# A change to a kernel

A Trainium2 kernel in Tile for eight cores. Each change is traced through the code before it is run; then its result is given, and at the end why.

## The inputs

From the reference program:

~~~python
D_MODEL = 1024
BATCH = 1
SEQ = 256
DEPTH = 2
D_RNN = D_MODEL
RG_HEADS = 4
RG_BLOCK = D_RNN // RG_HEADS
RG_CONV_WIDTH = 4
RG_C = 8.0
D_CONV = D_MODEL
CONV_KERNEL = 31
D_FF = D_MODEL * 7 // 2
N_EXPERTS = 8
TOP_K = 2
D_FF_EXPERT = D_MODEL * 7 // 2
RMS_EPS = 1e-6
LN_EPS = 1e-5
kernel_name = "hybrid_rglru_conformer_moe_trunk"
_drawn_inputs = setup_float32
def setup_float32(seed: int = 0) -> dict:
    key = jax.random.key(0)
    ks = jax.random.split(key, 32)
    f32 = jnp.float32
    n_even = (DEPTH + 1) // 2
    n_odd = DEPTH // 2
    def nrm(k, shape, fan_in):
        return jax.random.normal(k, shape, f32) * (fan_in ** -0.5)
    def small(k, shape, scale=0.02):
        return jax.random.normal(k, shape, f32) * scale
    u = jax.random.uniform(ks[11], (n_even, D_RNN), f32, minval=0.9, maxval=0.999)
    rec_lambda = jnp.log(u) - jnp.log1p(-u)
    return {
        "x": jax.random.normal(ks[0], (BATCH, SEQ, D_MODEL), f32),
        "norm_mix": 1.0 + small(ks[1], (DEPTH, D_MODEL)),
        "norm_ffn": 1.0 + small(ks[2], (DEPTH, D_MODEL)),
        "norm_out": 1.0 + small(ks[3], (D_MODEL,)),
        "rec_w_in": nrm(ks[4], (n_even, D_MODEL, 2 * D_RNN), D_MODEL),
        "rec_conv_w": nrm(ks[5], (n_even, RG_CONV_WIDTH, D_RNN), RG_CONV_WIDTH),
        "rec_conv_b": small(ks[6], (n_even, D_RNN)),
        "rec_gate_a_w": nrm(ks[7], (n_even, RG_HEADS, RG_BLOCK, RG_BLOCK), RG_BLOCK),
        "rec_gate_a_b": small(ks[8], (n_even, RG_HEADS, RG_BLOCK)),
        "rec_gate_x_w": nrm(ks[9], (n_even, RG_HEADS, RG_BLOCK, RG_BLOCK), RG_BLOCK),
        "rec_gate_x_b": small(ks[10], (n_even, RG_HEADS, RG_BLOCK)),
        "rec_lambda": rec_lambda,
        "rec_w_out": nrm(ks[12], (n_even, D_RNN, D_MODEL), D_RNN),
        "ffn_w_gate_up": nrm(ks[13], (n_even, D_MODEL, 2 * D_FF), D_MODEL),
        "ffn_w_down": nrm(ks[14], (n_even, D_FF, D_MODEL), D_FF),
        "cnv_w_pw1": nrm(ks[15], (n_odd, D_MODEL, 2 * D_CONV), D_MODEL),
        "cnv_b_pw1": small(ks[16], (n_odd, 2 * D_CONV)),
        "cnv_dw_w": nrm(ks[17], (n_odd, CONV_KERNEL, D_CONV), CONV_KERNEL),
        "cnv_dw_b": small(ks[18], (n_odd, D_CONV)),
        "cnv_ln_g": 1.0 + small(ks[19], (n_odd, D_CONV)),
        "cnv_ln_b": small(ks[20], (n_odd, D_CONV)),
        "cnv_w_pw2": nrm(ks[21], (n_odd, D_CONV, D_MODEL), D_CONV),
        "cnv_b_pw2": small(ks[22], (n_odd, D_MODEL)),
        "moe_router": nrm(ks[23], (n_odd, D_MODEL, N_EXPERTS), D_MODEL),
        "moe_w_gate_up": nrm(ks[24], (n_odd, N_EXPERTS, D_MODEL, 2 * D_FF_EXPERT), D_MODEL),
        "moe_w_down": nrm(ks[25], (n_odd, N_EXPERTS, D_FF_EXPERT, D_MODEL), D_FF_EXPERT),
    }
def setup_float32(seed=0):
    import zlib
    import numpy as np
    out = dict(_drawn_inputs(seed))
    spreads = {}
    factors = {'norm_out': 27.07,
     'rec_gate_a_b': 8.0,
     'rec_gate_x_b': 8.0,
     'cnv_ln_b': 2.967,
     'cnv_b_pw1': 3.46,
     'cnv_dw_b': 2.718,
     'cnv_ln_g': 2.818}
    for name, (base, spread) in spreads.items():
        noise = np.random.default_rng([zlib.crc32(name.encode()), seed]).standard_normal(out[name].shape)
        drawn = base * np.exp(spread * noise) if base else spread * noise
        out[name] = __import__('jax').numpy.asarray(drawn.astype(out[name].dtype))
    for name, factor in factors.items():
        out[name] = (out[name] * factor).astype(out[name].dtype)
    return out
def setup_inputs():
    return {k: jnp.asarray(v).astype(jnp.bfloat16) for k, v in setup_float32(0).items()}
~~~

## The kernel

This version passes the check below.

~~~python
import concourse.bass as bass
import concourse.tile as tile
from concourse import mybir, masks
BF = mybir.dt.bfloat16
FH = mybir.dt.float16
F32 = mybir.dt.float32
U32 = mybir.dt.uint32
I32 = mybir.dt.int32
A = mybir.AluOpType
ACT = mybir.ActivationFunctionType
ET = mybir.EngineType
PSUM = bass.MemoryType.PSUM
EIGHT = ("core_a", "core_b", "hbm")
HEAD = ("core_a", "core_b")
GROUPS = [list(range(8))]
P = 128
T = 256
CAP = 128
CAPS = (80, 96, 112, 128)
FE = 3584
RMS_EPS = 1e-6
LN_EPS = 1e-5
def input_shard_spec():
    return {
        "rec_gate_a_w": (None, HEAD, None, "hbm"),
        "rec_gate_x_w": (None, HEAD, None, "hbm"),
        "rec_gate_a_b": (None, HEAD, "hbm"),
        "rec_gate_x_b": (None, HEAD, "hbm"),
        "rec_conv_w": (None, None, HEAD),
        "rec_conv_b": (None, HEAD),
        "rec_lambda": (None, EIGHT),
        "rec_w_out": (None, None, EIGHT),
        "ffn_w_down": (None, EIGHT, None),
        "cnv_dw_w": (None, None, EIGHT),
        "cnv_dw_b": (None, EIGHT),
        "moe_w_gate_up": (None, EIGHT, None, None),
        "moe_w_down": (None, EIGHT, None, None),
    }
def kernel(tc, ins, outs):
    with tc.manual_schedule(engines={ET.PE, ET.DVE, ET.Activation, ET.Pool, ET.SP}):
        body(tc, ins, outs)
def body(tc, ins, outs):
    nc = tc.nc
    out = outs[0]
    V, G, S, PE, SP = nc.vector, nc.gpsimd, nc.scalar, nc.tensor, nc.sync
    def exchange(dst, src, repeat=None, rearrange=None):
        with tc.collective(replica_groups=GROUPS, shared_outs=[dst], sems=1) as cc:
            (recv,) = cc.sems
            inc = cc.remote_dma_broadcast_einops(dst, src, remote_sem=recv, repeat=repeat, rearrange=rearrange)
            cc.wait_inc(recv, inc, acquire=[dst])
    def exchange_stats(dst, src, sdst, ssrc):
        with tc.collective(replica_groups=GROUPS, shared_outs=[dst, sdst], sems=2) as cc:
            r0, r1 = cc.sems
            i0 = cc.remote_dma_broadcast_einops(dst, src, remote_sem=r0, repeat="R p f -> S p R f")
            i1 = cc.remote_dma_broadcast_einops(sdst, ssrc(), remote_sem=r1, repeat="R p f -> S p R f")
            cc.wait_inc(r0, i0, acquire=[dst])
            cc.wait_inc(r1, i1, acquire=[sdst])
    def load(out, in_, after=None):
        d = SP.dma_start(out=out, in_=in_)
        if after is not None:
            tc.add_manual_dep(d.ins, after.ins.name, mybir.DependencyInfo(mybir.DependencyClass.Sync, mybir.DependencyReason.DATA), reason="pace")
        return d
    with (
        tc.tile_pool(name="persist", bufs=1) as pool,
        tc.tile_pool(name="work", bufs=1) as work,
        tc.tile_pool(name="region", bufs=1) as region,
        tc.tile_pool(name="psum", bufs=1, space=PSUM) as psum,
    ):
        def ps(tag, dt=F32, n=512):
            return psum.tile([P, n], dt, name="ps_" + tag, tag=tag)
        def at(offset, shape, dt, name):
            return region.tile(shape, dt, name=name, tag=name, offset=offset)
        def slot(tag, shape, dt, name):
            return work.tile(shape, dt, name=name, tag=tag)
        xs = slot("slot0", [P, 2, 1024], BF, "xs")
        for k in range(2):
            load(xs[:, k, :], ins["x"][0, k * P:(k + 1) * P, :])
        pid = nc.partition_id()
        own = pid % 2
        rown = at(72704, [16, P], BF, "rown")
        rowa = at(72704 + 256, [13, P], BF, "rowa")
        S.dma_start(out=rown[:], in_=ins["norm_mix"].rearrange("l (k p) -> (l k) p", p=P))
        ident = work.tile([P, P], BF, name="ident")
        masks.make_identity(nc, ident[:])
        for i in range(2):
            G.dma_start(out=rowa[4 * i:4 * i + 4, :], in_=ins["rec_conv_w"][0][:, i * P:i * P + P])
        G.dma_start(out=rowa[8:10, :], in_=ins["rec_conv_b"][0].rearrange("(k p) -> k p", p=P))
        G.dma_start(out=rowa[10:11, :], in_=ins["rec_gate_a_b"][0])
        G.dma_start(out=rowa[11:12, :], in_=ins["rec_gate_x_b"][0])
        G.dma_start(out=rowa[12:13, :], in_=ins["rec_lambda"][:, :])
        rowb = at(72704 + 512, [82, P], BF, "rowb")
        w_in = ins["rec_w_in"][0].rearrange("(k p) n -> p k n", p=P)
        wx = at(0, [P, 8, T], BF, "wx")
        load(wx[:], w_in[:, :, bass.ds((pid // 2) * T + 1024, T)])
        wy = at(4096, [P, 8, P], BF, "wy")
        load(wy[:], w_in[:, :, bass.ds(pid * P, P)])
        gw = at(22528, [P, 2, 2, P], BF, "gw")
        for g, nm in enumerate(("rec_gate_a_w", "rec_gate_x_w")):
            load(gw[:, g], ins[nm][0, 0].rearrange("(k p) n -> p k n", p=P))
        xo = at(23552, [P, 2, P], BF, "xo")
        load(xo[:], ins["x"][0].rearrange("(k p) n -> p k n", p=P)[:, :, bass.ds(pid * P, P)])
        wout = at(20480, [P, 8, P], BF, "wout")
        load(wout[:], ins["rec_w_out"][0].rearrange("(k p) n -> p k n", p=P))
        fgu = at(6144, [P, 8, 7, P], BF, "fgu")
        fsrc = ins["ffn_w_gate_up"][0].rearrange("(k p) n -> p k n", p=P)
        for h in range(2):
            load(fgu[:, :, 3 * h:3 * h + 3, :].rearrange("p k i n -> p k (i n)"), fsrc[:, :, bass.ds(pid * 448 + FE * h, 384)])
        for h in range(2):
            load(fgu[:, :, 6, 64 * h:64 * h + 64], fsrc[:, :, bass.ds(pid * 448 + FE * h + 384, 64)])
        rt = work.tile([P, 8, 8], BF, name="rt")
        load(rt[:], ins["moe_router"][0].rearrange("(k p) e -> p k e", p=P))
        load(rowb[0:2, :], ins["cnv_b_pw1"][0].rearrange("(h n) -> h n", h=2)[:, bass.ds(pid * P, P)])
        fdn = at(40960, [P, 4, 1024], BF, "fdn")
        load(fdn[:, 0:3, :], ins["ffn_w_down"][0, 0:384, :].rearrange("(k p) n -> p k n", p=P))
        onesb = work.tile([P, P], BF, name="onesb")
        V.memset(onesb[:], 1.0)
        onesf = work.tile([P, P], F32, name="onesf")
        V.memset(onesf[:], 1.0)
        pw = ps("f")
        for _ in range(11):
            PE.matmul(pw[:, 0:P], lhsT=onesb[:], rhs=onesb[:], start=True, stop=True)
        mhalf = work.tile([P, 2], F32, name="mhalf")
        V.memset(mhalf[:], -0.5)
        identh = work.tile([P, P], FH, name="identh")
        V.tensor_copy(identh[:], ident[:])
        identf = work.tile([P, P], F32, name="identf")
        V.tensor_copy(identf[:], ident[:])
        ident4 = at(24064, [P, P], BF, "ident4")
        V.tensor_scalar(ident4[:], ident[:], 4.0, None, A.mult)
        upper = work.tile([P, P], BF, name="upper")
        G.affine_select(out=upper[:], in_=onesb[:], pattern=[[1, P]], compare_op=A.is_gt, fill=0.0, base=0, channel_multiplier=-1)
        iota = work.tile([P, CAP], FH, name="iota")
        G.iota(iota[:], [[1, CAP]], base=0, channel_multiplier=0, allow_small_or_imprecise_dtypes=True)
        G.dma_start(out=rowb[2:33, :], in_=ins["cnv_dw_w"][0])
        G.dma_start(out=rowb[33:34, :], in_=ins["cnv_dw_b"][:, :])
        G.dma_start(out=rowb[34:50, :], in_=ins["norm_ffn"].rearrange("l (k p) -> (l k) p", p=P))
        for i, nm in enumerate(("cnv_ln_g", "cnv_ln_b", "cnv_b_pw2")):
            G.dma_start(out=rowb[50 + 8 * i:58 + 8 * i, :], in_=ins[nm][0].rearrange("(k p) -> k p", p=P))
        limits = work.tile([1, 4], F32, name="limits")
        for i, c in enumerate(CAPS):
            V.memset(limits[:, i:i + 1], float(c))
        invh = work.tile([P, P], FH, name="invh")
        V.memset(invh[:], 1.0 / 1024)
        invb = work.tile([P, P], BF, name="invb")
        V.memset(invb[:], 1.0 / 1024)
        fill = work.tile([P, T], BF, name="fill")
        V.memset(fill[:], 0.5)
        def warm(n, src=None, tag="f"):
            pw = ps(tag)
            src = fill[:] if src is None else src
            for _ in range(n):
                PE.matmul(pw[:, 0:T], lhsT=onesb[:] if src.dtype == BF else identh[:], rhs=src, start=True, stop=True)
        def rstd(dst, src, n, eps):
            V.tensor_scalar(dst, src, 1.0 / n, eps, A.mult, A.add)
            np_, w = dst.shape
            G.tensor_tensor(dst, dst, mhalf[:np_, :w], A.pow)
        def spread(r2, name, o=None):
            dd = slot("dd", [P, 2, P], F32, "dd")
            pb = ps("m")
            for t in range(2):
                V.tensor_scalar(dd[:, t, :], identf[:], r2[:, t:t + 1], None, A.mult)
            for t in range(2):
                PE.matmul(pb[:, t * P:t * P + P], lhsT=onesf[:], rhs=dd[:, t, :], start=True, stop=True)
            if o is None:
                return pb
            rb = at(o, [P, T], F32, "rb" + name)
            S.copy(rb[:], pb[:, 0:T])
            return rb
        veca = work.tile([P, 29], F32, name="veca")
        pv = ps("y0", BF, 1024)
        ss = work.tile([P, 2], F32, name="ss")
        rs = work.tile([P, 2], F32, name="rs")
        col = work.tile([P, 12], F32, name="col")
        junk = slot("slot4", [P, 2, 1024], BF, "junk")
        for t in range(2):
            S.activation(junk[:, t, :], xs[:, t, :], ACT.Square, accum_out=ss[:, t:t + 1])
        xT = slot("slot3", [P, 8, T], FH, "xT")
        pxs = [ps("g", BF, 1024), ps("u", BF, 1024)]
        for t in range(2):
            for k in range(8):
                PE.transpose(pxs[k // 4][:, (k % 4) * T + t * P:(k % 4) * T + t * P + P], xs[:, t, k * P:k * P + P], ident[:])
            if t == 0:
                PE.transpose(pv[:, 0:16], rown[:], ident[:16, :16])
                V.tensor_copy(veca[:, 13:29], pv[:, 0:16])
                for _ in range(4):
                    PE.matmul(pw[:, 0:P], lhsT=onesb[:], rhs=onesb[:], start=True, stop=True)
        pv1 = ps("y1", BF, 1024)
        PE.transpose(pv1[:, 0:13], rowa[:], ident[:13, :13])
        def gain(k):
            src = pxs[k // 4][:, (k % 4) * T:(k % 4) * T + T]
            if k % 3 == 2:
                S.activation(xT[:, k, :], src, ACT.Copy, scale=veca[:, 13 + k:14 + k])
            else:
                V.tensor_scalar(xT[:, k, :], src, veca[:, 13 + k:14 + k], None, A.mult)
        for k in range(8):
            gain(k)
            if k == 1:
                rstd(rs[:], ss[:], 1024, RMS_EPS)
        V.tensor_copy(veca[:, 0:13], pv1[:, 0:13])
        V.scalar_tensor_tensor(col[:, 0:1], veca[:, 12:13], -1.0, veca[:, 12:13], A.mult, A.min)
        dgr = at(38912, [P, 8, P], BF, "dgr")
        for i in range(4, 8):
            G.tensor_scalar(dgr[:, i, :], ident[:], veca[:, i:i + 1], None, A.mult)
        px0, px1, py = ps("g2"), ps("u2"), ps("y1")
        warm(2)
        for k in range(8):
            PE.matmul(px0[:, 0:T], lhsT=wx[:, k, 0:P], rhs=xT[:, k, :], start=(k == 0), stop=(k == 7))
            PE.matmul(px1[:, 0:T], lhsT=wx[:, k, P:T], rhs=xT[:, k, :], start=(k == 0), stop=(k == 7))
        rb0 = spread(rs, "x")
        for k in range(8):
            PE.matmul(py[:, 0:T], lhsT=wy[:, k, :], rhs=xT[:, k, :], start=(k == 0), stop=(k == 7))
        for i in range(4):
            V.tensor_scalar(dgr[:, i, :], ident[:], veca[:, i:i + 1], None, A.mult)
        xpad = at(24576, [P, 2, T + 3], FH, "xpad")
        V.memset(xpad[:, :, 0:3], 0.0)
        rbs = at(65536, [P, T], F32, "rbs")
        S.copy(rbs[:], rb0[:, 0:T])
        S.activation(col[:, 1:2], col[:, 0:1], ACT.Exp)
        S.activation(col[:, 2:3], col[:, 1:2], ACT.Ln, bias=1.0)
        S.activation(col[:, 11:12], col[:, 0:1], ACT.Exp)
        V.tensor_tensor(xpad[:, 0, 3:], px0[:, 0:T], rbs[:], A.mult)
        V.tensor_tensor(xpad[:, 1, 3:], px1[:, 0:T], rbs[:], A.mult)
        V.tensor_scalar(col[:, 3:4], veca[:, 12:13], -1.0, 0.0, A.mult, A.max)
        V.tensor_scalar(col[:, 8:10], veca[:, 10:12], 0.5, None, A.mult)
        yv = at(27680, [P, T], F32, "yv")
        V.tensor_tensor(yv[:], py[:, 0:T], rbs[:], A.mult)
        y2 = at(28704, [P, T], F32, "y2")
        pc = [ps("g"), ps("y0")]
        for h in range(2):
            for j in range(4):
                PE.matmul(pc[h][:, 0:T], lhsT=dgr[:, 4 * h + j, :], rhs=xpad[:, h, j:j + T], start=(j == 0), stop=(j == 3))
        xc = at(25632, [P, 2, T], FH, "xc")
        V.tensor_scalar(xc[:, 0, :], pc[0][:, 0:T], veca[:, 8:9], None, A.add)
        S.activation(xc[:, 1, :], pc[1][:, 0:T], ACT.Identity, bias=veca[:, 9:10])
        S.activation(y2[:], yv[:], ACT.Square)
        pgr, pgi = ps("u"), ps("g2")
        for g, dst in ((0, pgr), (1, pgi)):
            for k in range(2):
                PE.matmul(dst[:, 0:T], lhsT=gw[:, g, k, :], rhs=xc[:, k, :], start=(k == 0), stop=(k == 1))
        V.tensor_tensor(col[:, 4:5], col[:, 2:3], col[:, 3:4], A.add)
        V.tensor_scalar(col[:, 6:7], col[:, 4:5], -8.0, None, A.mult)
        V.tensor_scalar(y2[:], y2[:], 0.044715, 1.0, A.mult, A.add)
        V.tensor_tensor(y2[:], y2[:], yv[:], A.mult)
        ty = at(29728, [P, T], F32, "ty")
        tr = at(30752, [P, 2, T], F32, "tr")
        S.activation(tr[:, 0, :], pgr[:, 0:T], ACT.Tanh, scale=0.5, bias=col[:, 8:9])
        a2 = at(33824, [P, T], F32, "a2")
        S.activation(a2[:], tr[:, 0, :], ACT.Exp, scale=col[:, 6:7], bias=col[:, 6:7])
        S.activation(tr[:, 1, :], pgi[:, 0:T], ACT.Tanh, scale=0.5, bias=col[:, 9:10])
        S.activation(ty[:], y2[:], ACT.Tanh, scale=0.7978845608028654)
        xcf = at(26656, [P, T], F32, "xcf")
        V.tensor_copy(xcf[:], xc[:, bass.ds(own, 1), :].rearrange("p o t -> p (o t)"))
        u = at(35872, [P, T], F32, "u")
        V.scalar_tensor_tensor(u[:], tr[:, 1, :], 1.0, xcf[:], A.add, A.mult)
        ge2 = at(37920, [P, T], F32, "ge2")
        V.scalar_tensor_tensor(ge2[:], ty[:], 1.0, yv[:], A.add, A.mult)
        mu = at(34848, [P, T], F32, "mu")
        S.activation(mu[:], a2[:], ACT.Sqrt, scale=-1.0, bias=1.0)
        av = at(32800, [P, T], F32, "av")
        S.activation(av[:], a2[:], ACT.Sqrt)
        V.tensor_tensor(u[:], u[:], mu[:], A.mult)
        hs = at(36896, [P, T], F32, "hs")
        V.tensor_tensor_scan(hs[:], av[:], u[:], 0.0, A.mult, A.add)
        yh = at(64512, [P, T], FH, "yh")
        V.tensor_tensor(yh[:], hs[:], ge2[:], A.mult)
        S.activation(col[:, 7:8], col[:, 0:1], ACT.Silu)
        yg = slot("slot2", [P, 8, T], FH, "yg")
        exchange(yg[:], yh[:], repeat="R p f -> S p R f")
        vecb = work.tile([P, 74], F32, name="vecb")
        pv2 = ps("m", BF, 1024)
        warm(20)
        PE.transpose(pv2[:, 0:74], rowb[0:74, :], ident[:74, :74])
        V.tensor_copy(vecb[:], pv2[:, 0:74])
        hg = work.tile([P, 1], F32, name="hg")
        V.tensor_scalar(hg[:], vecb[:, 1:2], 0.5, None, A.mult)
        dgc = at(49152, [P, 31, P], BF, "dgc")
        def taps(a, b):
            for j in range(a, b):
                m = V.tensor_scalar(dgc[:, j, :], ident[:], vecb[:, 2 + j:3 + j], 0.5, A.mult, A.mult)
            return m
        m_p1 = taps(0, 3)
        taps(3, 11)
        wh = work.tile([P, 7], F32, name="wh")
        V.tensor_scalar(wh[:], vecb[:, 26:33], 0.5, None, A.mult)
        warm(12, yh[:])
        ph = ps("m")
        for t in range(2):
            PE.matmul(ph[:, t * P:t * P + P], lhsT=xo[:, t, :], rhs=ident4[:], start=(t == 0), stop=False)
        for k in range(8):
            PE.matmul(ph[:, 0:T], lhsT=wout[:, k, :], rhs=yg[:, k, :], start=False, stop=(k == 7))
        h1b = at(65536 + 6720, [P, T], FH, "h1b")
        S.activation(h1b[:], ph[:, 0:T], ACT.Copy, scale=0.25)
        h1g = slot("slot0", [P, 8, T], FH, "h1g")
        sg1 = work.tile([P, 8, 2], F32, name="sg1")
        sg2 = work.tile([P, 8, 2], F32, name="sg2")
        pace = []
        def token_squares(src, name):
            def make():
                sq = at(66560 if name == "1" else 67584, [P, T], BF, "sq" + name)
                S.activation(sq[:], src, ACT.Square)
                pst = ps("y0")
                for t in range(2):
                    PE.matmul(pst[:, t:t + 1], lhsT=sq[:, t * P:t * P + P], rhs=onesb[:, 0:1], start=True, stop=True)
                st = work.tile([P, 2], F32, name="st" + name)
                pace.append(V.tensor_copy(st[:], pst[:, 0:2]))
                return st[:]
            return make
        exchange_stats(h1g[:], h1b[:], sg1[:], token_squares(h1b[:], "1"))
        pw1 = at(57344, [P, 2, 8, P], BF, "pw1")
        psrc = ins["cnv_w_pw1"][0].rearrange("(k p) n -> p k n", p=P)
        load(pw1[:, 0], psrc[:, :, bass.ds(pid * P, P)], after=m_p1)
        load(pw1[:, 1], psrc[:, :, bass.ds(pid * P + 1024, P)])
        taps(11, 24)
        warm(14, h1b[:])
        def token_rstd(sg, name):
            r2 = work.tile([P, 2], F32, name="r2" + name)
            V.tensor_reduce(r2[:], sg[:].rearrange("p r t -> p t r"), mybir.AxisListType.X, A.add)
            rstd(r2[:], r2[:], 1024, RMS_EPS)
            return r2
        hn = slot("slot3", [P, 8, T], FH, "hn")
        for k in range(8):
            V.tensor_scalar(hn[:, k, :], h1g[:, k, :], vecb[:, 34 + k:35 + k], None, A.mult)
        r1 = token_rstd(sg1, "a")
        gsrc = ins["moe_w_gate_up"][0, 0].rearrange("(k p) (h n) -> p k h n", p=P, h=2)
        dsrc = ins["moe_w_down"][0, 0].rearrange("(k p) n -> p k n", p=P)
        gu = [None] * 7
        wd = [None] * 7
        bulk = []
        for b in range(7):
            bulk += [("g", b, 0, 0), ("g", b, 1, 0), ("g", b, 0, 1), ("g", b, 1, 1)]
            if b:
                bulk += [("d", b - 1, 0, 0), ("d", b - 1, 0, 1)]
        bulk += [("d", 6, 0, 0), ("d", 6, 0, 1)]
        def load_bulk(n, after=None):
            for _ in range(n):
                kind, b, h, q = bulk.pop(0)
                if kind == "g":
                    if gu[b] is None:
                        gu[b] = pool.tile([P, 8, 2, 512], BF, name="gu%d" % b) if b < 6 else at(0, [P, 8, 2, 512], BF, "gu6")
                    load(gu[b][:, 4 * q:4 * q + 4, h, :], gsrc[:, 4 * q:4 * q + 4, h, b * 512:b * 512 + 512], after)
                else:
                    if wd[b] is None:
                        wd[b] = at((24576, 32768, 40960, 49152, 57344, 65536, 16384)[b], [P, 4, 1024], BF, "wd%d" % b)
                    load(wd[b][:, 2 * q:2 * q + 2, :], dsrc[:, 4 * b + 2 * q:4 * b + 2 * q + 2, :], after)
                after = None
        load(fdn[0:64, 3, :], ins["ffn_w_down"][0, 384:448, :], after=pace[0])
        g4 = at(22528, [4, 2, T], BF, "g4")
        load(g4[:, 0, :], ins["norm_ffn"][1].rearrange("(j f) -> j f", j=4))
        load(g4[:, 1, :], ins["norm_out"].rearrange("(j f) -> j f", j=4))
        load_bulk(8)
        pf = [ps("g"), ps("g2"), ps("u"), ps("u2")]
        for i in range(4):
            for k in range(8):
                if i < 3:
                    for h in range(2):
                        PE.matmul(pf[i][:, h * T:h * T + T], lhsT=fgu[:, k, 3 * h + i, :], rhs=hn[:, k, :],
                                  start=(k == 0 and h == 0), stop=(k == 7 and h == 1))
                else:
                    PE.matmul(pf[3][:, 0:T], lhsT=fgu[:, k, 6, :], rhs=hn[:, k, :], start=(k == 0), stop=(k == 7))
            if i == 0:
                rb1 = spread(r1, "a", 65536)
        actf = at(61440, [P, 4, T], FH, "actf")
        gs = slot("slot5", [P, 4, T], F32, "gs")
        us = slot("slot2", [P, 4, T], F32, "us")
        for i in range(4):
            m = P if i < 3 else 64
            V.tensor_tensor(gs[0:m, i, :], pf[i][0:m, 0:T], rb1[0:m, :], A.mult)
            S.activation(gs[0:m, i, :], gs[0:m, i, :], ACT.Silu)
            usl = pf[i][:, T:2 * T] if i < 3 else pf[3][64:P, 0:T]
            V.tensor_tensor(us[0:m, i, :], usl, rb1[P - m:P, :], A.mult)
            V.tensor_tensor(actf[0:m, i, :], us[0:m, i, :], gs[0:m, i, :], A.mult)
        part = slot("slot4", [P, 8, T], FH, "part")
        pd = [ps("y0"), ps("y1"), ps("g"), ps("g2"), ps("u")]
        def fdown(bk, i):
            m = P if i < 3 else 64
            w = 2 if bk < 3 else 1
            for c in range(w):
                ch = 2 * bk + c if bk < 4 else 7
                PE.matmul(pd[bk][:, c * T:c * T + T], lhsT=fdn[0:m, i, ch * P:ch * P + P], rhs=actf[0:m, i, :],
                          start=(i == 0 and c == 0), stop=(i == 3 and c == w - 1))
        for i in range(3):
            fdown(0, i)
            fdown(1, i)
        fdown(0, 3)
        fdown(1, 3)
        for i in range(4):
            fdown(2, i)
        for i in range(4):
            fdown(3, i)
            fdown(4, i)
        for bk in range(3):
            o = part[:, 2 * bk:2 * bk + 2, :].rearrange("p a b -> p (a b)")
            if bk == 1:
                V.tensor_copy(o, pd[bk][:])
            else:
                S.copy(o, pd[bk][:])
        m_p3 = V.tensor_copy(part[:, 6, :], pd[3][:, 0:T])
        S.copy(part[:, 7, :], pd[4][:, 0:T])
        prt = slot("slot1", [P, 8, T], FH, "prt")
        exchange(prt[:], part[:], rearrange="R p S f -> S p R f")
        s4 = at(70208, [4, 4, 32], BF, "s4")
        V.tensor_copy(s4[:], ident[0:4, 0:4].unsqueeze(2).to_broadcast([4, 4, 32]))
        pgg = ps("y0")
        PE.matmul(pgg[:], lhsT=s4[:].rearrange("p a b -> p (a b)"), rhs=g4[:].rearrange("p a b -> p (a b)"), start=True, stop=True)
        gfo = work.tile([P, 2, T], BF, name="gfo")
        S.copy(gfo[:].rearrange("p a b -> p (a b)"), pgg[:])
        blk = work.tile([P, P], F32, name="blk")
        for j in range(4):
            V.tensor_scalar(blk[:, 32 * j:32 * j + 32], identf[:, 0:32], 1.0 / 1024, None, A.mult)
            for i in range(1, 4):
                V.scalar_tensor_tensor(blk[:, 32 * j:32 * j + 32], identf[:, 32 * i:32 * i + 32], 1.0 / 1024,
                                       blk[:, 32 * j:32 * j + 32], A.mult, A.add)
        warm(16, part[:, 6, :])
        ph2 = ps("m")
        PE.matmul(ph2[:, 0:T], lhsT=identh[:], rhs=h1b[:], start=True, stop=False)
        for k in range(8):
            PE.matmul(ph2[:, 0:T], lhsT=identh[:], rhs=prt[:, k, :], start=False, stop=(k == 7))
        h2b = at(65536 + 7232, [P, T], FH, "h2b")
        V.tensor_copy(h2b[:], ph2[:, 0:T])
        h2g = slot("slot2", [P, 8, T], FH, "h2g")
        exchange_stats(h2g[:], h2b[:], sg2[:], token_squares(ph2[:, 0:T], "2"))
        load_bulk(1, after=m_p3)
        warm(13, h2b[:])
        hn2 = slot("slot3", [P, 8, T], FH, "hn2")
        r2 = token_rstd(sg2, "b")
        for k in range(8):
            V.tensor_scalar(hn2[:, k, :], h2g[:, k, :], veca[:, 21 + k:22 + k], None, A.mult)
        pw2 = at(0, [P, 8, 1024], BF, "pw2")
        w2src = ins["cnv_w_pw2"][0].rearrange("(k p) n -> p k n", p=P)
        for h in range(2):
            load(pw2[:, 4 * h:4 * h + 4, :], w2src[:, 4 * h:4 * h + 4, :], after=pace[1])
        load_bulk(2)
        pvg, pvv = ps("g"), ps("u")
        for k in range(8):
            PE.matmul(pvg[:, 0:T], lhsT=pw1[:, 1, k, :], rhs=hn2[:, k, :], start=(k == 0), stop=(k == 7))
        def pvv_part(ks):
            for k in ks:
                PE.matmul(pvv[:, 0:T], lhsT=pw1[:, 0, k, :], rhs=hn2[:, k, :], start=(k == 0), stop=(k == 7))
        pvv_part(range(0, 3))
        rb2 = spread(r2, "b", 66560 + 2048)
        pvv_part(range(3, 8))
        warm(8)
        tg = at(66560, [P, T], F32, "tg")
        V.tensor_tensor(tg[:], pvg[:, 0:T], rb2[:], A.mult)
        S.activation(tg[:], tg[:], ACT.Tanh, scale=0.5, bias=hg[:])
        tv = slot("slot1", [P, T], F32, "tv")
        V.tensor_tensor(tv[:], pvv[:, 0:T], rb2[:], A.mult)
        V.tensor_scalar(tv[:], tv[:], vecb[:, 0:1], None, A.add)
        up = at(65536 + 4096, [P, 30 + T], FH, "up")
        V.memset(up[:, 0:30], 0.0)
        V.scalar_tensor_tensor(up[:, 30:], tg[:], 1.0, tv[:], A.add, A.mult)
        pcv = ps("m")
        for j in range(24):
            PE.matmul(pcv[:, 0:T], lhsT=dgc[:, j, :], rhs=up[:, j:j + T], start=(j == 0), stop=False)
        cacc = at(67584, [P, T], FH, "cacc")
        V.tensor_scalar(cacc[:], up[:, 24:24 + T], wh[:, 0:1], None, A.mult)
        for j in range(25, 31):
            V.scalar_tensor_tensor(cacc[:], up[:, j:j + T], wh[:, j - 24:j - 23], cacc[:], A.mult, A.add)
        PE.matmul(pcv[:, 0:T], lhsT=identh[:], rhs=cacc[:], start=False, stop=True)
        uc = at(65024, [P, T], FH, "uc")
        S.activation(uc[:], pcv[:, 0:T], ACT.Identity, bias=vecb[:, 33:34])
        ut = work.tile([P, 8, 32], FH, name="ut")
        exchange(ut[:], uc[:].rearrange("p (s t) -> p s t", s=8), rearrange="R p S f -> S p R f")
        h2o = work.tile([P, 8, 32], FH, name="h2o")
        m_p5 = V.tensor_copy(h2o[:], h2g[:, :, bass.ds(pid * 32, 32)])
        V.tensor_tensor(h2o[:], h2o[:], vecb[:, 66:74].unsqueeze(2).to_broadcast([P, 8, 32]), A.add)
        S.activation(col[:, 8:9], col[:, 11:12], ACT.Sqrt)
        warm(9, uc[:])
        load_bulk(5, after=m_p5)
        pl, pq = ps("g"), ps("u")
        for k in range(8):
            PE.matmul(pl[:, 0:32], lhsT=invh[:], rhs=ut[:, k, :], start=(k == 0), stop=(k == 7))
        un = at(65536 + 5696, [P, 8, 32], F32, "un")
        V.tensor_tensor(un[:], ut[:], pl[:, 0:32].unsqueeze(1).to_broadcast([P, 8, 32]), A.subtract)
        usq = at(65536 + 4672, [P, 8, 32], BF, "usq")
        S.activation(usq[:], un[:], ACT.Square)
        ug = slot("slot1", [P, 8, 32], F32, "ug")
        V.tensor_tensor(ug[:], un[:], vecb[:, 50:58].unsqueeze(2).to_broadcast([P, 8, 32]), A.mult)
        warm(8)
        for k in range(8):
            PE.matmul(pq[:, 0:32], lhsT=invb[:], rhs=usq[:, k, :], start=(k == 0), stop=(k == 7))
        vr = work.tile([P, 2, 32], F32, name="vr")
        V.tensor_scalar(vr[:, 0, :], pq[:, 0:32], 1.0, LN_EPS, A.mult, A.add)
        S.activation(vr[:, 0, :], vr[:, 0, :], ACT.Sqrt)
        S.activation(col[:, 9:10], col[:, 0:1], ACT.Silu)
        V.reciprocal(vr[:, 1, :], vr[:, 0, :])
        V.tensor_tensor(ug[:], ug[:], vr[:, 1, :].unsqueeze(1).to_broadcast([P, 8, 32]), A.mult)
        V.tensor_tensor(ug[:], ug[:], vecb[:, 58:66].unsqueeze(2).to_broadcast([P, 8, 32]), A.add)
        sl = work.tile([P, 8, 32], FH, name="sl")
        S.activation(sl[:], ug[:], ACT.Silu)
        warm(14)
        p3 = ps("g2")
        for k in range(8):
            for j in range(4):
                PE.matmul(p3[32 * j:32 * j + 32, 0:T], lhsT=sl[:, k, :], rhs=pw2[:, k, j * T:j * T + T], start=(k == 0), stop=False)
        for k in range(8):
            j, o = k // 2, (k % 2) * P
            PE.matmul(p3[32 * j:32 * j + 32, o:o + P], lhsT=h2o[:, k, :], rhs=identh[:], start=False, stop=(k % 2 == 1))
        s3 = work.tile([P, 2], F32, name="s3")
        jk = slot("dd", [P, T], F32, "jk")
        def row_rstd(src, o, early=None, mid=None):
            S.activation(jk[:], src, ACT.Square, accum_out=s3[:, o:o + 1])
            if early:
                early()
            pr = ps("m")
            PE.matmul(pr[:, 0:1], lhsT=blk[:], rhs=s3[:, o:o + 1], start=True, stop=True)
            r = work.tile([P, 1], F32, name="rr%d" % o)
            if mid:
                mid()
            rstd(r[:], pr[:, 0:1], 1.0, RMS_EPS)
            return r
        hm = work.tile([P, T], FH, name="hm")
        V.tensor_tensor(hm[:], p3[:, 0:T], gfo[:, 0, :], A.mult)
        ha = slot("slot0", [P, 2, 1024], FH, "ha")
        gates = work.tile([32, 9], F32, name="gates")
        ga = work.tile([P, 2, 9], F32, name="ga")
        with tc.collective(replica_groups=GROUPS, shared_outs=[ha[:], ga[:]], sems=2) as cc:
            rh, rg = cc.sems
            inc = 0
            for j in range(4):
                for x in range(2):
                    inc += cc.remote_dma_broadcast_einops(
                        ha[:, x, j * T:j * T + T], hm[32 * j + 16 * x:32 * j + 16 * x + 16, :],
                        remote_sem=rh, repeat="R t f -> S (R t) f")
            ptr = ps("u", FH, 1024)
            hmT = work.tile([P, 2, P], FH, name="hmT")
            def early():
                for o in range(2):
                    PE.transpose(ptr[:, o * P:o * P + P], hm[:, o * P:o * P + P], identh[:])
            def mid():
                pace.append(V.tensor_copy(hmT[:], ptr[:, 0:2 * P].rearrange("p (a b) -> p a b", a=2)))
            r3 = row_rstd(p3[:, 0:T], 0, early, mid)
            plg = ps("g")
            for k in range(8):
                j, o = k // 2, k % 2
                PE.matmul(plg[0:32, 0:8], lhsT=hmT[:, o, 32 * j:32 * j + 32], rhs=rt[:, k, :], start=(k == 0), stop=(k == 7))
            lgt = work.tile([32, 8], F32, name="lgt")
            V.tensor_copy(lgt[:], plg[0:32, 0:8])
            m8 = work.tile([32, 8], F32, name="m8")
            pace.append(V.max(m8[:], lgt[:]))
            df = work.tile([32, 2], F32, name="df")
            V.tensor_tensor(df[:, 0:1], m8[:, 0:1], m8[:, 1:2], A.subtract)
            i8 = work.tile([32, 8], U32, name="i8")
            V.max_index(i8[:], m8[:], lgt[:])
            V.tensor_tensor(df[:, 0:1], df[:, 0:1], r3[0:32, :], A.mult)
            S.activation(df[:, 1:2], df[:, 0:1], ACT.Tanh, scale=0.5)
            V.tensor_copy(gates[:, 8:9], r3[0:32, :])
            i8f = work.tile([32, 2], F32, name="i8f")
            V.tensor_copy(i8f[:], i8[:, 0:2])
            gt = work.tile([32, 3, 8], F32, name="gt")
            for i in range(2):
                V.tensor_scalar(gt[:, i, :], iota[0:32, 0:8], i8f[:, i:i + 1], 0.5, A.is_equal, A.mult)
            V.tensor_tensor(gt[:, 2, :], gt[:, 0, :], gt[:, 1, :], A.subtract)
            V.tensor_tensor(gt[:, 0, :], gt[:, 0, :], gt[:, 1, :], A.add)
            m_p7 = V.scalar_tensor_tensor(gates[:, 0:8], gt[:, 2, :], df[:, 1:2], gt[:, 0, :], A.mult, A.add)
            ginc = 0
            for x in range(2):
                ginc += cc.remote_dma_broadcast_einops(ga[:, x, :], gates[16 * x:16 * x + 16, :], remote_sem=rg, repeat="R t e -> S (R t) e")
            load_bulk(1, after=pace[3])
            cc.wait_inc(rh, inc, acquire=[ha[:]])
            cc.wait_inc(rg, ginc, acquire=[ga[:]])
        h3 = work.tile([P, T], F32, name="h3")
        V.tensor_copy(h3[:], p3[:, 0:T])
        warm(15, hmT[:].rearrange("p a b -> p (a b)"))
        load_bulk(len(bulk), after=m_p7)
        mk = work.tile([P, 2], BF, name="mk")
        V.tensor_scalar(mk[:], ga[:, :, bass.ds(pid, 1)].rearrange("p x o -> p (x o)"), 0.0, None, A.is_gt)
        mr = work.tile([P, 2], F32, name="mr")
        V.tensor_tensor(mr[:], mk[:], ga[:, :, 8], A.mult)
        pp = ps("m")
        PE.matmul(pp[:, 0:2], lhsT=upper[:], rhs=mk[:], start=True, stop=False)
        PE.matmul(pp[:, 1:2], lhsT=onesb[:], rhs=mk[:, 0:1], start=False, stop=False)
        for x in range(2):
            PE.matmul(pp[:, 2:3], lhsT=onesb[:], rhs=mk[:, x:x + 1], start=False, stop=(x == 1))
        pos = work.tile([P, 3], F32, name="pos")
        V.tensor_copy(pos[:], pp[:, 0:3])
        hT = slot("slot3", [P, 8, CAP], FH, "hT")
        sel = work.tile([P, 2, CAP], FH, name="sel")
        selg = work.tile([P, 2, CAP], FH, name="selg")
        def select(dst, scale):
            for x in range(2):
                V.tensor_scalar(dst[:, x, :], iota[:], pos[:, x:x + 1], scale[:, x:x + 1], A.is_equal, A.mult)
        def gather():
            for h in range(2):
                pgt = ps(("g", "u")[h])
                for kk in range(4):
                    for x in range(2):
                        PE.matmul(pgt[:, kk * CAP:kk * CAP + CAP], lhsT=ha[:, x, (4 * h + kk) * P:(4 * h + kk + 1) * P], rhs=sel[:, x, :], start=(x == 0), stop=(x == 1))
                S.copy(hT[:, 4 * h:4 * h + 2, :], pgt[:, 0:2 * CAP].rearrange("p (a b) -> p a b", a=2))
                V.tensor_copy(hT[:, 4 * h + 2:4 * h + 4, :], pgt[:, 2 * CAP:4 * CAP].rearrange("p (a b) -> p a b", a=2))
        select(sel, mr)
        over = work.tile([1, 4], F32, name="over")
        V.tensor_scalar(over[:], limits[:], pos[0:1, 2:3], None, A.is_lt)
        arm = work.tile([1, 1], I32, name="arm")
        with nc.allow_low_precision("small integer"):
            V.tensor_reduce(arm[:], over[:], mybir.AxisListType.X, A.add)
        gather()
        gm = work.tile([P, 2], F32, name="gm")
        V.tensor_copy(gm[:], ga[:, :, bass.ds(pid, 1)].rearrange("p x o -> p (x o)"))
        select(selg, gm)
        sgT = work.tile([P, 2, 2, P], FH, name="sgT")
        sgs = slot("slot5", [P, 2, 512], F32, "sgs")
        ye = slot("slot2", [P, 2, 1024], FH, "ye")
        yo = slot("slot4", [P, 2, 1024], FH, "yo")
        am = [work.tile([P, 512], FH, name="am%d" % i) for i in range(2)]
        def act(b, n, o):
            pgb = ps("g2" if b % 2 == 0 else "g")
            pub = ps("u2" if b % 2 == 0 else "u")
            for h, dst in ((0, pgb), (1, pub)):
                for i in range(4):
                    for k in range(8):
                        PE.matmul(dst[:, i * n:i * n + n], lhsT=gu[b][:, k, h, i * P:i * P + P], rhs=hT[:, k, 0:n], start=(k == 0), stop=(k == 7))
            yield
            S.activation(sgs[:, b % 2, 0:4 * n], pgb[:, 0:4 * n], ACT.Silu)
            V.tensor_tensor(am[b % 2][:, 0:4 * n], sgs[:, b % 2, 0:4 * n], pub[:, 0:4 * n], A.mult)
            yield
        def down(yp, b, n, order):
            w = CAP if b < 2 else n
            for i, h in order:
                PE.matmul(yp[h][:], lhsT=am[b % 2][:, i * w:i * w + CAP], rhs=wd[b][:, i, h * 512:h * 512 + 512],
                          start=(b == 0 and i == 0), stop=(b == 6 and i == 3))
        both = [(i, h) for i in range(4) for h in range(2)]
        def head(yp, o):
            a = act(0, CAP, o)
            next(a)
            psg = ps("m", FH, 1024)
            for x in range(2):
                PE.transpose(psg[:, x * P:x * P + P], selg[:, x, :], identh[:])
            next(a)
            a = act(1, CAP, o)
            next(a)
            down(yp, 0, CAP, both)
            V.tensor_copy(sgT[:, o, :, :], psg[:, 0:2 * P].rearrange("p (a b) -> p a b", a=2))
            next(a)
        def rest(yp, n, last, o):
            for b in range(2, 7):
                a = act(b, n, o)
                next(a)
                down(yp, b - 1, n, both)
                next(a)
            down(yp, 6, n, [(i, h) for h in range(2) for i in range(4)])
            for h in range(2):
                S.copy(ye[0:n, o, h * 512:h * 512 + 256], yp[h][0:n, 0:256])
                V.tensor_copy(ye[0:n, o, h * 512 + 256:h * 512 + 512], yp[h][0:n, 256:512])
                if last:
                    scatter(n, o, h)
        def scatter(n, o, h):
            for x in range(2):
                po = ps(("g", "g2", "u", "u2")[2 * x + h])
                for i in range(o + 1):
                    m = P if i < o else n
                    PE.matmul(po[:], lhsT=sgT[0:m, i, x, :], rhs=ye[0:m, i, h * 512:h * 512 + 512], start=(i == 0), stop=(i == o))
                if x:
                    V.tensor_copy(yo[:, x, h * 512:h * 512 + 512], po[:])
                else:
                    S.copy(yo[:, x, h * 512:h * 512 + 512], po[:])
        dispatch = {e: nc.values_load(arm[0:1, 0:1], engines=[e], min_val=0, max_val=4) for e in (ET.PE, ET.DVE, ET.Activation)}
        hint = tc.switch_hint(dispatch, 5, "expert")
        yp = [ps("y0"), ps("y1")]
        head(yp, 0)
        for case in tc.Switch(dispatch, 5, hint):
            if case < 4:
                rest(yp, CAPS[case], True, 0)
            else:
                rest(yp, CAP, False, 0)
                V.tensor_scalar(pos[:], pos[:], -float(CAP), None, A.add)
                select(sel, mr)
                gather()
                select(selg, gm)
                head(yp, 1)
                rest(yp, CAP, True, 1)
        yr = slot("slot1", [P, 8, T], FH, "yr")
        with tc.collective(replica_groups=GROUPS, shared_outs=[yr[:]], sems=1) as cc:
            (recv,) = cc.sems
            inc = 0
            for j in range(4):
                for x in range(2):
                    inc += cc.remote_dma_broadcast_einops(
                        yr[32 * j + 16 * x:32 * j + 16 * x + 16, :, :], yo[:, x, j * T:j * T + T],
                        remote_sem=recv, rearrange="R (S t) f -> S t R f")
            cc.wait_inc(recv, inc, acquire=[yr[:]])
        pf3 = ps("y0")
        PE.matmul(pf3[:, 0:T], lhsT=identf[:], rhs=h3[:], start=True, stop=False)
        for k in range(8):
            PE.matmul(pf3[:, 0:T], lhsT=identh[:], rhs=yr[:, k, :], start=False, stop=(k == 7))
        r4 = row_rstd(pf3[:, 0:T], 1)
        of = work.tile([P, T], BF, name="of")
        V.scalar_tensor_tensor(of[:], pf3[:, 0:T], r4[:], gfo[:, 1, :], A.mult, A.mult)
        oa = slot("slot2", [P, 8, T], BF, "oa")
        exchange(oa[:], of[:], repeat="R p f -> S p R f")
        for j in range(4):
            (nc.sync, nc.scalar)[j % 2].dma_start(
                out=out[0].rearrange("(r t) n -> t r n", r=8)[:, :, j * T:j * T + T], in_=oa[32 * j:32 * j + 32, :, :])
~~~

## The check

Each version is built for the chip and then run in the instruction-level simulator with its race detector on. The run must end, and the outputs must be finite and agree with the reference within bounds. A version can fail by a data race, a semaphore race, a deadlock, NaN or inf, wrong values, a read of memory that it has not written, or a refusal by the build. The simulator fills memory that was never written with NaN and refuses most reads of bytes that still belong to an earlier tile. Tile gives a tile its slot at its first write; tiles of one tag take their slots in the order in which the code first writes them, while other ready work may be reordered; a deadlock over slots is found when the kernel is built.

## Change 1, to the kernel above

~~~diff
--- before.py
+++ after.py
@@ -83,7 +83,7 @@
         ident = work.tile([P, P], BF, name="ident")
         masks.make_identity(nc, ident[:])
         for i in range(2):
-            G.dma_start(out=rowa[4 * i:4 * i + 4, :], in_=ins["rec_conv_w"][0][:, i * P:i * P + P])
+            S.dma_start(out=rowa[4 * i:4 * i + 4, :], in_=ins["rec_conv_w"][0][:, i * P:i * P + P])
         G.dma_start(out=rowa[8:10, :], in_=ins["rec_conv_b"][0].rearrange("(k p) -> k p", p=P))
         G.dma_start(out=rowa[10:11, :], in_=ins["rec_gate_a_b"][0])
         G.dma_start(out=rowa[11:12, :], in_=ins["rec_gate_x_b"][0])
@@ -131,11 +131,6 @@
         G.affine_select(out=upper[:], in_=onesb[:], pattern=[[1, P]], compare_op=A.is_gt, fill=0.0, base=0, channel_multiplier=-1)
         iota = work.tile([P, CAP], FH, name="iota")
         G.iota(iota[:], [[1, CAP]], base=0, channel_multiplier=0, allow_small_or_imprecise_dtypes=True)
-        G.dma_start(out=rowb[2:33, :], in_=ins["cnv_dw_w"][0])
-        G.dma_start(out=rowb[33:34, :], in_=ins["cnv_dw_b"][:, :])
-        G.dma_start(out=rowb[34:50, :], in_=ins["norm_ffn"].rearrange("l (k p) -> (l k) p", p=P))
-        for i, nm in enumerate(("cnv_ln_g", "cnv_ln_b", "cnv_b_pw2")):
-            G.dma_start(out=rowb[50 + 8 * i:58 + 8 * i, :], in_=ins[nm][0].rearrange("(k p) -> k p", p=P))
         limits = work.tile([1, 4], F32, name="limits")
         for i, c in enumerate(CAPS):
             V.memset(limits[:, i:i + 1], float(c))
@@ -154,11 +149,15 @@
             V.tensor_scalar(dst, src, 1.0 / n, eps, A.mult, A.add)
             np_, w = dst.shape
             G.tensor_tensor(dst, dst, mhalf[:np_, :w], A.pow)
-        def spread(r2, name, o=None):
+        def spread_diag(r2):
             dd = slot("dd", [P, 2, P], F32, "dd")
-            pb = ps("m")
             for t in range(2):
                 V.tensor_scalar(dd[:, t, :], identf[:], r2[:, t:t + 1], None, A.mult)
+            return dd
+        def spread(r2, name, o=None, dd=None):
+            if dd is None:
+                dd = spread_diag(r2)
+            pb = ps("m")
             for t in range(2):
                 PE.matmul(pb[:, t * P:t * P + P], lhsT=onesf[:], rhs=dd[:, t, :], start=True, stop=True)
             if o is None:
@@ -185,10 +184,9 @@
                 for _ in range(4):
                     PE.matmul(pw[:, 0:P], lhsT=onesb[:], rhs=onesb[:], start=True, stop=True)
         pv1 = ps("y1", BF, 1024)
-        PE.transpose(pv1[:, 0:13], rowa[:], ident[:13, :13])
         def gain(k):
             src = pxs[k // 4][:, (k % 4) * T:(k % 4) * T + T]
-            if k % 3 == 2:
+            if k >= 4:
                 S.activation(xT[:, k, :], src, ACT.Copy, scale=veca[:, 13 + k:14 + k])
             else:
                 V.tensor_scalar(xT[:, k, :], src, veca[:, 13 + k:14 + k], None, A.mult)
@@ -196,16 +194,22 @@
             gain(k)
             if k == 1:
                 rstd(rs[:], ss[:], 1024, RMS_EPS)
+        px0, px1, py = ps("g2"), ps("u2"), ps("f")
+        for k in (0, 4, 1, 5, 2, 6, 3, 7):
+            if k == 1:
+                PE.transpose(pv1[:, 0:13], rowa[:], ident[:13, :13])
+            PE.matmul(px0[:, 0:T], lhsT=wx[:, k, 0:P], rhs=xT[:, k, :], start=(k == 0), stop=(k == 7))
+            PE.matmul(px1[:, 0:T], lhsT=wx[:, k, P:T], rhs=xT[:, k, :], start=(k == 0), stop=(k == 7))
         V.tensor_copy(veca[:, 0:13], pv1[:, 0:13])
         V.scalar_tensor_tensor(col[:, 0:1], veca[:, 12:13], -1.0, veca[:, 12:13], A.mult, A.min)
         dgr = at(38912, [P, 8, P], BF, "dgr")
         for i in range(4, 8):
             G.tensor_scalar(dgr[:, i, :], ident[:], veca[:, i:i + 1], None, A.mult)
-        px0, px1, py = ps("g2"), ps("u2"), ps("y1")
-        warm(2)
-        for k in range(8):
-            PE.matmul(px0[:, 0:T], lhsT=wx[:, k, 0:P], rhs=xT[:, k, :], start=(k == 0), stop=(k == 7))
-            PE.matmul(px1[:, 0:T], lhsT=wx[:, k, P:T], rhs=xT[:, k, :], start=(k == 0), stop=(k == 7))
+        G.dma_start(out=rowb[2:33, :], in_=ins["cnv_dw_w"][0])
+        G.dma_start(out=rowb[33:34, :], in_=ins["cnv_dw_b"][:, :])
+        G.dma_start(out=rowb[34:50, :], in_=ins["norm_ffn"].rearrange("l (k p) -> (l k) p", p=P))
+        for i, nm in enumerate(("cnv_ln_g", "cnv_ln_b", "cnv_b_pw2")):
+            G.dma_start(out=rowb[50 + 8 * i:58 + 8 * i, :], in_=ins[nm][0].rearrange("(k p) -> k p", p=P))
         rb0 = spread(rs, "x")
         for k in range(8):
             PE.matmul(py[:, 0:T], lhsT=wy[:, k, :], rhs=xT[:, k, :], start=(k == 0), stop=(k == 7))
@@ -214,7 +218,7 @@
         xpad = at(24576, [P, 2, T + 3], FH, "xpad")
         V.memset(xpad[:, :, 0:3], 0.0)
         rbs = at(65536, [P, T], F32, "rbs")
-        S.copy(rbs[:], rb0[:, 0:T])
+        V.tensor_copy(rbs[:], rb0[:, 0:T])
         S.activation(col[:, 1:2], col[:, 0:1], ACT.Exp)
         S.activation(col[:, 2:3], col[:, 1:2], ACT.Ln, bias=1.0)
         S.activation(col[:, 11:12], col[:, 0:1], ACT.Exp)
@@ -268,7 +272,7 @@
         exchange(yg[:], yh[:], repeat="R p f -> S p R f")
         vecb = work.tile([P, 74], F32, name="vecb")
         pv2 = ps("m", BF, 1024)
-        warm(20)
+        warm(36)
         PE.transpose(pv2[:, 0:74], rowb[0:74, :], ident[:74, :74])
         V.tensor_copy(vecb[:], pv2[:, 0:74])
         hg = work.tile([P, 1], F32, name="hg")
@@ -410,7 +414,7 @@
             for i in range(1, 4):
                 V.scalar_tensor_tensor(blk[:, 32 * j:32 * j + 32], identf[:, 32 * i:32 * i + 32], 1.0 / 1024,
                                        blk[:, 32 * j:32 * j + 32], A.mult, A.add)
-        warm(16, part[:, 6, :])
+        warm(14, part[:, 6, :])
         ph2 = ps("m")
         PE.matmul(ph2[:, 0:T], lhsT=identh[:], rhs=h1b[:], start=True, stop=False)
         for k in range(8):
@@ -422,8 +426,11 @@
         load_bulk(1, after=m_p3)
         warm(13, h2b[:])
         hn2 = slot("slot3", [P, 8, T], FH, "hn2")
-        r2 = token_rstd(sg2, "b")
-        for k in range(8):
+        for k in range(8):
+            if k == 1:
+                r2 = token_rstd(sg2, "b")
+            if k == 6:
+                dd2 = spread_diag(r2)
             V.tensor_scalar(hn2[:, k, :], h2g[:, k, :], veca[:, 21 + k:22 + k], None, A.mult)
         pw2 = at(0, [P, 8, 1024], BF, "pw2")
         w2src = ins["cnv_w_pw2"][0].rearrange("(k p) n -> p k n", p=P)
@@ -436,8 +443,8 @@
         def pvv_part(ks):
             for k in ks:
                 PE.matmul(pvv[:, 0:T], lhsT=pw1[:, 0, k, :], rhs=hn2[:, k, :], start=(k == 0), stop=(k == 7))
+        rb2 = spread(r2, "b", 66560 + 2048, dd2)
         pvv_part(range(0, 3))
-        rb2 = spread(r2, "b", 66560 + 2048)
         pvv_part(range(3, 8))
         warm(8)
         tg = at(66560, [P, T], F32, "tg")
@@ -462,8 +469,8 @@
         ut = work.tile([P, 8, 32], FH, name="ut")
         exchange(ut[:], uc[:].rearrange("p (s t) -> p s t", s=8), rearrange="R p S f -> S p R f")
         h2o = work.tile([P, 8, 32], FH, name="h2o")
-        m_p5 = V.tensor_copy(h2o[:], h2g[:, :, bass.ds(pid * 32, 32)])
-        V.tensor_tensor(h2o[:], h2o[:], vecb[:, 66:74].unsqueeze(2).to_broadcast([P, 8, 32]), A.add)
+        V.tensor_copy(h2o[:], h2g[:, :, bass.ds(pid * 32, 32)])
+        m_p5 = V.tensor_tensor(h2o[:], h2o[:], vecb[:, 66:74].unsqueeze(2).to_broadcast([P, 8, 32]), A.add)
         S.activation(col[:, 8:9], col[:, 11:12], ACT.Sqrt)
         warm(9, uc[:])
         load_bulk(5, after=m_p5)
@@ -516,12 +523,11 @@
         ga = work.tile([P, 2, 9], F32, name="ga")
         with tc.collective(replica_groups=GROUPS, shared_outs=[ha[:], ga[:]], sems=2) as cc:
             rh, rg = cc.sems
-            inc = 0
-            for j in range(4):
-                for x in range(2):
-                    inc += cc.remote_dma_broadcast_einops(
-                        ha[:, x, j * T:j * T + T], hm[32 * j + 16 * x:32 * j + 16 * x + 16, :],
-                        remote_sem=rh, repeat="R t f -> S (R t) f")
+            def send(js):
+                return sum(cc.remote_dma_broadcast_einops(
+                    ha[:, x, j * T:j * T + T], hm[32 * j + 16 * x:32 * j + 16 * x + 16, :],
+                    remote_sem=rh, repeat="R t f -> S (R t) f") for j in js for x in range(2))
+            inc = send((0, 1))
             ptr = ps("u", FH, 1024)
             hmT = work.tile([P, 2, P], FH, name="hmT")
             def early():
@@ -530,6 +536,7 @@
             def mid():
                 pace.append(V.tensor_copy(hmT[:], ptr[:, 0:2 * P].rearrange("p (a b) -> p a b", a=2)))
             r3 = row_rstd(p3[:, 0:T], 0, early, mid)
+            inc += send((2, 3))
             plg = ps("g")
             for k in range(8):
                 j, o = k // 2, k % 2
@@ -561,7 +568,7 @@
             cc.wait_inc(rg, ginc, acquire=[ga[:]])
         h3 = work.tile([P, T], F32, name="h3")
         V.tensor_copy(h3[:], p3[:, 0:T])
-        warm(15, hmT[:].rearrange("p a b -> p (a b)"))
+        warm(27, hmT[:].rearrange("p a b -> p (a b)"))
         load_bulk(len(bulk), after=m_p7)
         mk = work.tile([P, 2], BF, name="mk")
         V.tensor_scalar(mk[:], ga[:, :, bass.ds(pid, 1)].rearrange("p x o -> p (x o)"), 0.0, None, A.is_gt)
@@ -639,10 +646,10 @@
                 down(yp, b - 1, n, both)
                 next(a)
             down(yp, 6, n, [(i, h) for h in range(2) for i in range(4)])
-            for h in range(2):
-                S.copy(ye[0:n, o, h * 512:h * 512 + 256], yp[h][0:n, 0:256])
-                V.tensor_copy(ye[0:n, o, h * 512 + 256:h * 512 + 512], yp[h][0:n, 256:512])
-                if last:
+            S.copy(ye[0:n, o, 0:512], yp[0][0:n, :])
+            V.tensor_copy(ye[0:n, o, 512:1024], yp[1][0:n, :])
+            if last:
+                for h in range(2):
                     scatter(n, o, h)
         def scatter(n, o, h):
             for x in range(2):
@@ -687,7 +694,11 @@
         of = work.tile([P, T], BF, name="of")
         V.scalar_tensor_tensor(of[:], pf3[:, 0:T], r4[:], gfo[:, 1, :], A.mult, A.mult)
         oa = slot("slot2", [P, 8, T], BF, "oa")
-        exchange(oa[:], of[:], repeat="R p f -> S p R f")
+        with tc.collective(replica_groups=GROUPS, shared_outs=[oa[:]], sems=2) as cc:
+            incs = [cc.remote_dma_broadcast_einops(oa[64 * i:64 * i + 64], of[64 * i:64 * i + 64, :], remote_sem=cc.sems[i], repeat="R p f -> S p R f")
+                    for i in range(2)]
+            for i in range(2):
+                cc.wait_inc(cc.sems[i], incs[i], acquire=[oa[64 * i:64 * i + 64]])
         for j in range(4):
             (nc.sync, nc.scalar)[j % 2].dma_start(
                 out=out[0].rearrange("(r t) n -> t r n", r=8)[:, :, j * T:j * T + T], in_=oa[32 * j:32 * j + 32, :, :])
~~~

### Trace

1. Hunks in order.
 (a) Two `rowa[0:8]` loads move from the Pool queue to the Activation queue.
 (b) The `rowb[2:74]` loads leave their early Pool position.
 (c) `spread` is split: `spread_diag` writes `dd`, and `spread` takes an optional `dd`.
 (d) The `pv1` transpose leaves its place, and `gain` gives k>=4 to Activation.
 (e) `py` goes to PSUM tag `f`, `warm(2)` goes, the `px0`/`px1` loop runs k as 0,4,1,5,2,6,3,7 with the `pv1` transpose at k==1, and the `rowb` loads come back after the `dgr` products.
 (f) `rbs` is copied by V.
 (g) Warm counts change: 20 to 36, 16 to 14, 15 to 27.
 (h) `token_rstd` and `spread_diag` move into the `hn2` loop, and `spread` for `rb2` precedes `pvv_part(range(0, 3))`.
 (i) `m_p5` names the `h2o` add.
 (j) The `ha` sends are split around `row_rstd`.
 (k) `ye` is copied one bank per engine, and the scatters follow.
 (l) The last exchange becomes two halves on two semaphores.

2. Hunk (a). Is every row of `rowa` still written? Rows 0:4 and 4:8 come from S, 8:10, 10, 11 and 12 from G. The transpose reads `rowa[:]`, 13 rows. Two queues write disjoint rows, and the Trainium skill's DMA page says no order holds between them except by semaphores. The reader is a tile access, so Tile waits for each writer. All 13 rows are covered before `PE.transpose(pv1[:, 0:13], rowa[:], ...)`.

3. Hunk (b). `rowb` rows: 0:2 from `load(rowb[0:2, :]...)`, 2:33, 33:34, 34:50, then 50:58, 58:66, 66:74. The reader is `rowb[0:74, :]`, in the `pv2` transpose much later in the code, so rows 74:82 stay unread. Can another tile take its bytes first? `rowb` occupies 73216 to 73472; `h2b` at 72768 to 73280 overlaps it, but is written after `vecb` has been copied. The new position puts the loads behind the G products on `dgr[:, 4:8]`, which need `veca`. That delays them and forms no loop unless `veca` needs `rowb`; it comes from `rowa` and `rown` only.

4. Hunks (d) and (e), accumulation. First trip k=0: start is true, stop false. Second trip k=4: neither. A middle trip k=5: neither. Last trip k=7: stop. Each of the eight k appears once, so `px0` in `g2` and `px1` in `u2` hold full sums. The `pv1` transpose lands between, in bank `y1`, so its clearing of written-bits touches neither open group.

5. Do these engines wait in a circle? PE order: k=0 needs `xT[:,0]` from V, k=4 needs `xT[:,4]` from S, then the transpose needs `rowa`. V order: gains 0 and 1, the `rstd` scaling, gains 2 and 3, then `V.tensor_copy(veca[:, 0:13], pv1[:, 0:13])`. S performs gains 4 to 7 after the two Square passes. V blocks on the transpose, which needs gain 0 (already done) and gain 4 (on S). The later products need gains 5, 6 and 7 on S and 1, 2, 3 on V, all ahead of the block. G does the `rs` power before the `dgr` products, so `spread_diag(rs)` on V has its input. No circle.

6. `gain` reads `veca[:, 13 + k:14 + k]`, at most column 20; columns 13:29 are written by `V.tensor_copy(veca[:, 13:29], pv[:, 0:16])` in the t==0 trip. The later write covers columns 0:13, disjoint. V reads `pxs[0]` (bank `g`) and S reads `pxs[1]` (bank `u`), so the two share no bank.

7. Tag `f`, one buffer. Tiles in first-write order: the early `pw`, then `py`, then the tile of `warm(36)`. Could a warm matmul overwrite `py` before `yv`? `warm(2)` is gone, and the next `warm` call stands after the `yh` exchange, later than `V.tensor_tensor(yv[:], py[:, 0:T], ...)`. Its first write must wait for `py`'s release, which that V read gives. V's read needs `rbs`, which needs `rb0`; those matmuls come before `py` on PE. Bank `y1` is next taken by `pd[1]`, long after `pv1` is read.

8. Hunk (f). V copies F32 from PSUM to SBUF, legal, one PSUM input. `rbs` is then read on V by the `xpad` products and `yv`; same-engine readers are still tracked by Tile.

9. Hunks (c) and (h). `r2` is made at k==1 and used at k==6, so the name exists. V: hn2[0], reduce, scaling, hn2[1..5], `dd2`, hn2[6], hn2[7]. The power on G sits between scaling and `dd2`; G needs nothing from V beyond the scaling. Tag `dd`: the "a" tile was read by its matmuls well before, and `jk` follows `dd2`. Bank `m`: `ph2`, then `spread`'s `pb`, then `pcv`; `ph2`'s readers `h2b` and `sq2` are both ahead. Moving `spread` before `pvv` leaves bank `u` alone, and `dd2` needs no PE result of this stage. `rb2` is still written before `tg` reads it.

10. Hunk (g). `hmT` flattened is 2*128 = 256 columns, matching `pw[:, 0:T]`; FP16 selects `identh`. More warm matmuls write only bank `f`.

11. Hunk (i). The add follows the copy on V, so the paced loads merely start one instruction later. Neither instruction depends on SP's later loads.

12. Hunk (j). Does the count still match? j=0,1 with x=0,1 is four sends; j=2,3 is four more; `inc` sums all eight, and `cc.wait_inc(rh, inc, ...)` stands after both. `hm` is complete before the first. Between them, `row_rstd` needs `p3`, `blk` and `s3`, none from the exchange. If G issues the sends, its order is four sends, power, four sends; the power waits on S, PE and V, which do not wait on later sends. The destination columns `j * T` still cover 0 to 1024. `pace` keeps its order: `hmT` copy at index 2, `V.max` at index 3.

13. Hunk (k). S writes `ye[0:n, o, 0:512]` and V writes 512:1024: full coverage, with one PSUM bank per engine. `scatter(n, o, h)` reads `h*512` to `h*512+512`, after both copies. For case 4, `rest(..., False, 0)` skips scatter, and `head(yp, 1)` restarts `yp` only after the copies release those banks; `ye[:, 0]` is full since n=128.

14. Hunk (l). Halves 0:64 and 64:128 each have p=64 on both sides, and i=0,1 use separate semaphores with separate waits, so no increment can meet the wrong wait. Output reads j=0,1 use rows 0:64 (first acquire), j=2,3 rows 64:128 (second). Together the acquires cover `shared_outs=[oa[:]]`. How the builder treats a partial acquire is not printed; the Trainium skill does not say. The `oa` slot after `ye` is governed by the collective as before.

15. Weighing: no fault was found on the printed lines. The riskiest new access is the output load from `oa` after a half acquire, closed by `cc.wait_inc(cc.sems[i], incs[i], acquire=[oa[64 * i:64 * i + 64]])`; the move of `py` to bank `f` comes next, closed by the `yv` read ahead of `warm(36)`. The forecast is a pass, with residual doubt over partial acquires and the split sends.

Verdict before the run: it passes the check (chance of passing: 88 in 100).

### Result

The version passed the check.

## Why change 1 passed

A near version read memory that it had not written, or went out of bounds:

~~~text
concourse.bass_interp.WorkerFailure: Worker process crashed during simulation: 1 (exit code 1), 2 (exit code 1), 3 (exit code 1), 4 (exit code 1), 5 (exit code 1), 6 (exit code 1), 7 (exit code 1), 8 (exit code 1)
Worker 1 raised RuntimeError: Attempt to read data for psum tensor ps_y1_226 (id: 5) accessed memory that's uninitialized
(The other workers' errors are in this exception's `raised`, and on stderr.)
~~~

From that version to this one:

~~~diff
--- before.py
+++ after.py
@@ -195,4 +195,10 @@
             if k == 1:
                 rstd(rs[:], ss[:], 1024, RMS_EPS)
+        px0, px1, py = ps("g2"), ps("u2"), ps("f")
+        for k in (0, 4, 1, 5, 2, 6, 3, 7):
+            if k == 1:
+                PE.transpose(pv1[:, 0:13], rowa[:], ident[:13, :13])
+            PE.matmul(px0[:, 0:T], lhsT=wx[:, k, 0:P], rhs=xT[:, k, :], start=(k == 0), stop=(k == 7))
+            PE.matmul(px1[:, 0:T], lhsT=wx[:, k, P:T], rhs=xT[:, k, :], start=(k == 0), stop=(k == 7))
         V.tensor_copy(veca[:, 0:13], pv1[:, 0:13])
         V.scalar_tensor_tensor(col[:, 0:1], veca[:, 12:13], -1.0, veca[:, 12:13], A.mult, A.min)
@@ -205,10 +211,4 @@
         for i, nm in enumerate(("cnv_ln_g", "cnv_ln_b", "cnv_b_pw2")):
             G.dma_start(out=rowb[50 + 8 * i:58 + 8 * i, :], in_=ins[nm][0].rearrange("(k p) -> k p", p=P))
-        px0, px1, py = ps("g2"), ps("u2"), ps("f")
-        for k in (0, 4, 1, 5, 2, 6, 3, 7):
-            if k == 1:
-                PE.transpose(pv1[:, 0:13], rowa[:], ident[:13, :13])
-            PE.matmul(px0[:, 0:T], lhsT=wx[:, k, 0:P], rhs=xT[:, k, :], start=(k == 0), stop=(k == 7))
-            PE.matmul(px1[:, 0:T], lhsT=wx[:, k, P:T], rhs=xT[:, k, :], start=(k == 0), stop=(k == 7))
         rb0 = spread(rs, "x")
         for k in range(8):
~~~

The easiest place to break was the moved `pv1` transpose. Before the change, `PE.transpose(pv1[:, 0:13], rowa[:], ident[:13, :13])` stood right after `pv1 = ps("y1", BF, 1024)`. Now it sits inside the `px0`/`px1` loop, under `if k == 1:`. The reader is `V.tensor_copy(veca[:, 0:13], pv1[:, 0:13])`. In the passing version the whole loop stands above that copy, so Tile, which by its description tracks RAW dependencies per traced instruction, makes the copy wait for the transpose.

The near version has the same loop text, but below the copy and the `rowb` loads. There the copy is traced while `pv1` has no writer, so nothing makes it wait for the later transpose. All eight workers crashed; worker 1 names `ps_y1_226` as uninitialized. Tag `y1` is `pv1`'s bank, and `py` has left it for `f`. The message does not name the instruction, but the other two `y1` tiles, `pd[1]` and `yp[1]`, are written and read by lines that the two versions share, so the reader is the copy.

Once placed above the copy, the order closes. PE reaches the transpose needing only `wx`, `xT[:, 0]` and `xT[:, 4]` for the products ahead of it, and `rowa` and `ident` for itself. Vector makes gains 0 to 3 before the copy and Scalar makes 4 to 7, so blocking the copy forms no cycle. The transpose writes `y1`, while the two open sums are in `g2` and `u2`.

On a chip. No chip run of this version is shown, and a pass in the simulator leaves that open.

The trace in hindsight. Step 5 decided it: it lists the copy after gains 2 and 3, notes "V blocks on the transpose", and shows PE can reach the transpose without anything behind that copy. Steps 4 and 7 add that bank `y1` is not shared with the open sums or with `py`. Yet no step asks whether the copy stands after the transpose in code order, which is what the near version got wrong; step 15 ranks the `oa` half acquire as riskiest instead. Step 14 left the partial acquire open; for eight cores it is settled that later accesses of the acquired buffers wait for the count, and the pass agrees. Step 12 rests on "If G issues the sends", which no printed line settles.

To carry over. When a PSUM producer is moved into a later loop, check that every reader of its tile still stands after it in code order, since Tile only makes a read wait for writers traced before it; then check that the blocked reader holds back nothing the producer needs.
